# A change to a kernel

A Trainium2 kernel in Tile. Each change is traced through the code before it is run; then its result is given, and at the end why.

## The inputs

From the reference program:

~~~python
D_MODEL = 1024
BATCH = 1
SEQ = 2048
DEPTH = 2
N_A_LAYERS = DEPTH // 2
N_B_LAYERS = DEPTH - N_A_LAYERS
SSM_EXPAND = 2
D_INNER = SSM_EXPAND * D_MODEL
SSM_HEAD_DIM = 64
SSM_HEADS = D_INNER // SSM_HEAD_DIM
SSM_GROUPS = 4
SSM_STATE = 128
CONV_WIDTH = 4
CHUNK = 256
CONV_DIM = D_INNER + 2 * SSM_GROUPS * SSM_STATE
SSM_IN_DIM = D_INNER + CONV_DIM + SSM_HEADS
MLA_HEADS = 16
QK_NOPE = 64
QK_ROPE = 32
V_HEAD = 64
Q_LORA = 384
KV_LORA = 256
ROPE_BASE = 10000.0
Q_BLOCK = 128
MLA_IN_DIM = Q_LORA + MLA_HEADS * V_HEAD
EPS = 1e-6
kernel_name = "yoco_mamba2_mla_hybrid"
~~~

## The kernel

This version passes the check below. Parts that the changes do not touch are left out, as marked.

~~~python
from contextlib import ExitStack, nullcontext
from itertools import zip_longest
import numpy as np
import concourse.bass as bass
import concourse.tile as tile
from concourse import mybir
from concourse._compat import with_exitstack
F32 = mybir.dt.float32
F32R = mybir.dt.float32r
BF16 = mybir.dt.bfloat16
F16 = mybir.dt.float16
I32 = mybir.dt.int32
AF = mybir.ActivationFunctionType
ALU = mybir.AluOpType
AX = mybir.AxisListType
PSUM = bass.MemoryType.PSUM
DRAM = bass.MemoryType.DRAM
P = 128
T = 2048
D = 1024
DI = 2048
G = 4
H = 32
NH = 16
EPS = 1e-6
TB = 512
NB = T // TB
KD = D // P
NEG = -1.0e30
WRAW = 5
WSP = 5
AHEAD = 10
UPS = (0, 1, 2, 3, 6, 4, 5)
SZ = 4
EV0 = ['big', 'Xp', 'big', 'Sp', 'wsp']
EV1 = ['big', 'yT', 'Xp', 'big', 'Sp']
HELD = 3
READY = 8
ORDERED = {mybir.EngineType.PE, mybir.EngineType.DVE, mybir.EngineType.Activation, mybir.EngineType.Pool}
ROOM = 1700, 1300, 900
TURN = 3
MSCALE = 64.0
LIFT = 2.75
MAGIC = 12582912.0
XSCALE = 1024.0
CSCALE = 2048.0
TINY = 2.0 ** -100
TWO_PI = 6.283185307179586
PI_LO = 3.1415925
INV = [
    1.0, 0.5623413324356079, 0.3162277638912201, 0.17782793939113617,
    0.10000000149011612, 0.05623413249850273, 0.03162277489900589, 0.017782794311642647,
    0.009999999776482582, 0.005623413249850273, 0.003162277629598975, 0.0017782794311642647,
    0.0010000000474974513, 0.000562341301701963, 0.0003162277571391314, 0.00017782794020604342,
]
PACKED = (("ident", P), ("triu", P), ("mask", P), ("g0", KD), ("go", 16), ("cw", 96), ("cb", 24),
          ("g1", KD), ("gk", KD), ("gkl", 2), ("gqs", 3), ("inv", 1),
          ("dtb", H), ("ea", H), ("Dsk", H))
PACK = sum(n for _, n in PACKED)
C1, C2, C3 = 6.28125, 1.93500518798828125e-3, 3.01991598196e-7
class Net:
    def __init__(self, tc, a):
        self.tc, self.nc, self.a = tc, tc.nc, a
        self.n = 0
        self.late = ["y", "Xd", "st0", "st1", "y", "Xd", "st2", "st3"]
    def name(self, s):
        self.n += 1
        return f"{s}_{self.n}"
    def t(self, pool, tag, shape, dt=F32, bufs=None):
        return pool.tile(shape, dt, name=self.name(tag), tag=tag, bufs=bufs)
    def mm3(self, out, l_hi, l_lo, r_hi, r_lo, start, stop):
        mm = self.nc.tensor.matmul
        mm(out, l_hi, r_hi, start=start, stop=False)
        mm(out, l_hi, r_lo, start=False, stop=False)
        mm(out, l_lo, r_hi, start=False, stop=stop)
    def sweep(self, nk, banks, weights, product, evacuate):
        ni, w = len(banks), {}
        order = [(k, i) for i in range(ni) for k in (0, 1)]
        order += [(k, i) for k in range(2, nk - 2) for i in range(ni)]
# ... lines 80 to 88 left out
    def split(self, hi, lo, src, scale=None):
        nc = self.nc
        if scale is None:
            nc.scalar.activation(hi, src, AF.Copy)
            nc.vector.tensor_tensor(lo, src, hi.bitcast(F32), ALU.subtract)
        else:
            nc.scalar.activation(hi, src, AF.Copy, scale=scale)
            nc.vector.scalar_tensor_tensor(lo, src, scale, hi.bitcast(F32), ALU.mult, ALU.subtract)
    def pair16(self, hi, lo, src, scale=1.0):
        self.nc.scalar.activation(hi, src, AF.Copy, scale=scale)
        self.nc.vector.scalar_tensor_tensor(lo, src, scale, hi, ALU.mult, ALU.subtract)
    def kept(self, d, k, made, last):
        if k not in made:
            with self.tc.high_priority(AHEAD):
                c = min(2, last - k)
                u = self.t(self.wp, "wsp", [P, c, 2, d.shape[3]], F16, bufs=WSP)
                self.nc.sync.dma_start(u, d[k:k + c].rearrange("k p s c -> p k s c"))
            for j in range(c):
                made[k + j] = u[:, j, 0], u[:, j, 1]
        return made[k]
    def kept_late(self, d):
        with self.tc.high_priority(AHEAD):
            tag = self.late[0]
            self.late = self.late[1:] + self.late[:1]
            u = self.t(self.sp, tag, [P, 2, TB], F16, bufs=1 if tag[:2] == "st" else 2)
            self.nc.sync.dma_start(u, d)
        return u[:, 0], u[:, 1]
    def powers(self, ss, n, up, down):
        v = self.nc.vector
        ps = self.t(self.pp, "tr", [P, TB], bufs=4)
        self.nc.tensor.matmul(ps[:, :n], self.ones, ss, start=True, stop=True)
        x = self.t(self.sm, "pwx", [P, 4])[:, :n]
        v.tensor_scalar(x, ps[:, :n], 1e-30, None, ALU.max)
# ... lines 122 to 129 left out
    def w_in(self, kind, g, k):
        w = self.a["ssm_w_in"][k * P:(k + 1) * P]
        if kind == 0:
            return w[:, DI + DI:DI + DI + 1024].rearrange("p (n q c) -> p n q c", n=2, q=G)[:, :, g, :]
        c0 = (2 - kind) * DI + g * 512
        return w[:, c0:c0 + 512]
    def scan(self, g, kinds, place, hold=False, early=0):
        nc = self.nc
        ss = self.t(self.sm, "ss", [P, 3, 4], bufs=2)
        todo = [(kind, i, 4 if kind == 0 else 2) for kind in kinds for i in range(2 if kind == 0 else 4)]
        def fetch(kind, i, per):
            x, n = place(kind), D // per
            for j in range(per):
                d = x[:, j * n:(j + 1) * n]
                nc.sync.dma_start(d.rearrange("p (n c) -> p n c", n=2) if kind == 0 else d,
                                  self.w_in(kind, g, per * i + j))
                if hold:
                    self.held[kind, g, per * i + j] = d
            return x
        ready = []
        for m, (kind, i, per) in enumerate(todo):
            while len(ready) < min(m + 1 + early, len(todo)):
                ready.append(fetch(*todo[len(ready)]))
            junk = self.t(self.sp, "yt", [P, D], BF16, bufs=2)
            nc.scalar.activation(junk, ready[m], AF.Square, accum_out=ss[:, kind, i:i + 1])
# ... lines 155 to 168 left out
    def settle(self):
        for d, u in self.owed:
            self.nc.sync.dma_start(d, u)
        self.owed = []
    def wpair(self, b, kind, g, k, w):
        if k in w:
            return w.pop(k)
        nc, n = self.nc, 256 if kind == 0 else 512
        with self.tc.high_priority(AHEAD):
            u = self.t(self.wp, "wsp", [P, 2, 2, n], F16, bufs=WSP)
            d = self.wi_d[kind][g, k // 2]
            if b == 0:
                raws = []
                for j in range(2):
                    raw = self.held.pop((kind, g, k + j), None)
                    if raw is None:
                        raw = self.t(self.wp, "wraw", [P, TB], bufs=WRAW)[:, :n]
                        nc.sync.dma_start(raw.rearrange("p (n c) -> p n c", n=2) if kind == 0 else raw,
# ... lines 187 to 214 left out
    def rows_rms(self, tiles, junk, width):
        nc = self.nc
        ms = self.t(self.sm, "ms", [P, 4])
        for i, (x, j) in enumerate(zip(tiles, junk)):
            nc.scalar.activation(j, x, AF.Square, scale=float(width) ** -0.5,
                                 accum_out=ms[:, i:i + 1])
        return self.rsqrt(self.sm, ms[:, :len(tiles)], len(tiles))
    def transposed(self, tiles, k, tag="tr"):
        ps = self.t(self.pp, tag, [P, TB], bufs=4)
        for i, x in enumerate(tiles):
            self.nc.tensor.transpose(ps[:, i * P:(i + 1) * P], x[:, k * P:(k + 1) * P], self.ident)
        return ps
    def constants(self, cp):
        nc, a = self.nc, self.a
        self.pack = cp.tile([P, PACK], F32, name="pack")
        self.idb = cp.tile([P, P], BF16, name="idb")
        self.mk = cp.tile([P, P], BF16, name="mk")
        at = 0
        for name, n in PACKED:
            setattr(self, name, self.pack[:, at:at + n])
            at += n
    def layer_constants(self, cp):
# ... lines 237 to 241 left out
        self.ones_r = cp.tile([P, P], F32R, name="ones")
        self.ones = self.ones_r.bitcast(F32)
        nc.vector.memset(self.ones, 1.0)
        self.halo = cp.tile([P, 24, 3], F32, name="halo")
        nc.vector.memset(self.halo, 0.0)
        self.halfpi = cp.tile([P, 1], F32, name="halfpi")
        nc.vector.memset(self.halfpi, TWO_PI / 4)
        self.wdt = cp.tile([P, KD, 2, H], F16, name="wdt")
        self.up, self.down = (cp.tile([P, G, 3], F32, name=n) for n in ("up", "down"))
        gu = self.t(self.sm, "hs", [P, 53], bufs=1)
        self.gu = gu[:, 0:6 * KD].rearrange("p (g n k) -> p g n k", g=2, n=3)
        self.half = cp.tile([P, G], F32, name="half")
        self.xdown = cp.tile([P, 1], F32, name="xdown")
        self.gou, self.wod = (cp.tile([P, n], F32, name=m) for m, n in (("gou", 16), ("wod", G)))
        self.ku = cp.tile([P, 1], F32, name="ku")
        self.gains = cp.tile([P, 2 * KD + 2 + 3 + 2], F32, name="gains")
        at = 0
# ... lines 259 to 261 left out
        self.mdown = cp.tile([P, 5], F32, name="mdown")
        self.kdown, self.qdown, self.ddown, self.gdown, self.ghalf = (self.mdown[:, i:i + 1] for i in range(5))
        self.dtdown = cp.tile([P, 1], F32, name="dtdown")
# ... lines 265 to 279 left out
        nc.scalar.activation(self.ea, self.ea, AF.Exp)
        nc.vector.tensor_copy(self.idb, self.ident)
        nc.vector.tensor_copy(self.mk, self.mask)
    def layers(self):
        with ExitStack() as ctx:
            tc = self.tc
            early = ExitStack()
            self.hh = early.enter_context(tc.tile_pool(name="hh", bufs=8, side="right"))
            self.wp = ctx.enter_context(tc.tile_pool(name="wp", bufs=4))
            self.sp = ctx.enter_context(tc.tile_pool(name="sp", bufs=2))
            cp = ctx.enter_context(tc.tile_pool(name="fc", bufs=1))
            self.fd = ctx.enter_context(tc.tile_pool(name="fd", bufs=2, space=DRAM))
            self.mamba(cp)
            self.mla(early)
    def mamba(self, cp):
# ... lines 295 to 304 left out
        def later(kind):
            return self.t(self.hh, "hx", [P, D], bufs=4)
        def together(*parts):
            for group in zip_longest(*parts):
                yield
        def beneath(part, *others):
            for _ in part:
                for other in others:
                    next(other, None)
                yield
        def behind(part, n):
            for _ in range(n):
                yield
            yield from part
        hold = self.scan(0, (0,), lambda kind: first.pop(0), True)
        rest = [self.scan(0, (kind,), lambda kind: first.pop(0), True) for kind in (1, 2)]
        ahead = self.scan(1, (0, 1, 2), later)
        for part in (hold, self.prep(0), rest[0], self.steps(0), together(self.xbc(0, 0), rest[1]),
# ... lines 323 to 325 left out
        def thinned(part, n):
            for m, _ in enumerate(part):
                yield
                if m % n == n - 1:
                    yield
        background = thinned(self.second_weights(), 2)
        for n, (b, g) in enumerate(items):
            parts, total = [], 0
            if n:
                parts.append(self.outp(*items[n - 1]))
                total += 8
            turned = fresh = iter(())
            if g == G - 2:
                fresh = thinned(self.rows_in(b + 1, self.a["x"][(b + 1) * TB:(b + 2) * TB] if b + 1 < NB
                                             else self.h_d[0:TB]), 1)
                parts[-1] = beneath(parts[-1], fresh)
                turned = behind(self.fill(b + 1), 2)
            if n + 1 < len(items):
                beside = iter(())
                if b == 0 and g < 2:
                    beside = self.scan(g + 2, (0, 1, 2), later, early=2)
                elif b == 1:
                    beside = thinned(self.out_power(g), 1)
                elif b:
                    beside = background
                parts += [beneath(self.xbc(*items[n + 1]), beside, fresh),
                          beneath(self.zgate(*items[n + 1]), beside, turned)]
                if b < 2 or (b, g) == (NB - 1, G - 2):
# ... lines 354 to 358 left out
            if g == G - 2:
                parts.append(turned)
                total += 2
                if b + 1 < NB:
                    parts.append(self.steps(b + 1))
                    total += 1
            scan, done, step = self.ssd(b, g), 0, 0
            for part in parts:
                for _ in part:
                    step += 1
                    while done * total < 20 * step and done < 20:
                        next(scan, None)
                        done += 1
            for _ in scan:
                pass
        self.tail = self.outp(*items[-1])
    def second_weights(self):
# ... lines 376 to 378 left out
        def make(todo):
            raws = []
            for m, (src, gain, d) in enumerate(todo):
# ... lines 382 to 391 left out
                yield
        def rows(w, k, c0, n):
            return w[k * P:(k + 1) * P, c0:c0 + n]
        w_in = a["mla_w_in"]
# ... lines 396 to 445 left out
    def second_powers(self):
        nc, v, a = self.nc, self.nc.vector, self.a
        ss, first = self.t(self.sm, "hs", [P, 53], bufs=1), (0, 4, 13, 21, 45)
        def rows(w, k, c0, n):
            return w[k * P:(k + 1) * P, c0:c0 + n]
        pieces = [(rows(a["kv_w_up"], k, c * TB, TB), self.gkl[:, k:k + 1], ((0, 0, TB),))
# ... lines 452 to 458 left out
        at, raws = list(first), []
# ... lines 460 to 492 left out
        for gain, made, i in ((self.gkl, self.gklu, 0), (self.gqs, self.gqu, 1), (self.gk, self.gku, 2),
                              (self.g1, self.g1u, 3)):
# ... lines 495 to 514 left out
    def prep(self, b):
        xs = self.xn.pop(b)
        self.xT[b] = []
        for k in range(KD):
            ps = self.transposed(xs, k)
            u = self.t(self.xq, "xT", [P, 2, TB], F16, bufs=8)
            self.pair16(u[:, 0, :], u[:, 1, :], ps, XSCALE)
            self.xT[b].append(u)
            if k % 4 == 3:
                yield
    def rows_in(self, b, src, tag="hx"):
        nc = self.nc
        for at in (0, 2 * P):
# ... lines 528 to 540 left out
    def fill(self, b):
        self.xT[b] = []
        for k in range(KD):
            u = self.t(self.xq, "xT", [P, 2, TB], F16, bufs=8)
            self.nc.sync.dma_start_transpose(u, self.xp_d[b][:, k * 2 * P:(k + 1) * 2 * P])
            self.xT[b].append(u)
            yield
# ... lines 548 to 550 left out
        for kind, chans, tag, bufs in ((0, [16 + g, 20 + g], "BC", 4), (1, [4 * g + j for j in range(4)], "xs", 8)):
            banks, made = [self.t(self.pp, "mm", [P, TB], bufs=4) for _ in chans], {}
            def weights(k):
                return self.wpair(b, kind, g, k, made)
            def product(bank, k, i, w, start, stop):
                s = slice(i * P, (i + 1) * P)
                self.mm3(bank, w[0][:, s], w[1][:, s], xT[k][:, 0, :], xT[k][:, 1, :], start, stop)
# ... lines 558 to 576 left out
        banks, out, made = [self.t(self.pp, "mm", [P, TB], bufs=4) for _ in range(4)], [], {}
        def weights(k):
            return self.wpair(b, 2, g, k, made)
        def product(bank, k, i, w, start, stop):
            s = slice(i * P, (i + 1) * P)
            self.mm3(bank, xT[k][:, 0, s], xT[k][:, 1, s], *w, start, stop)
        def evacuate(bank, i):
            sz = self.t(self.sp, "sz", [P, TB], bufs=SZ)
            nc.scalar.activation(sz, bank, AF.Tanh, scale=self.half[:, g:g + 1])
            nc.vector.scalar_tensor_tensor(sz, sz, 1.0, bank, ALU.add, ALU.mult)
            out.append(sz)
        yield from self.sweep(KD, banks, weights, product, evacuate)
        self.sz[b, g] = out
    def rows_out(self, g, n, j):
        r0 = g * 512 + j * P
        return self.a["ssm_w_out"][r0:r0 + P, n * TB:(n + 1) * TB]
# ... lines 593 to 645 left out
            def weights(j):
                return self.w_out(b, g, n, j, made)
            def product(bank, j, i, w, start, stop):
                self.mm3(bank, yT[i][:, 0, j, :], yT[i][:, 1, j, :], *w, start, stop)
            def evacuate(bank, i):
                hv = hs[i][:, n * 512:(n + 1) * 512]
                nc.vector.scalar_tensor_tensor(hv, bank, rr[:, i:i + 1], hv, ALU.mult, ALU.add)
# ... lines 653 to 656 left out
    def steps(self, b):
# ... lines 658 to 672 left out
        def tmp(tag):
            return self.t(self.sp, tag, [P, P])
        def b4(x):
            return x.unsqueeze(1).to_broadcast([P, 4, H])
        def v4(x):
            return x.rearrange("p (c h) -> p c h", c=4)
# ... lines 679 to 706 left out
        d = self.fd.tile([P, P], F32, name=self.name("cumT"), tag="cumT")
# ... lines 708 to 710 left out
    def ssd(self, b, g):
# ... lines 712 to 717 left out
        def v8(x):
            return x.rearrange("p (h d) -> p h d", h=8)
        def pair(tag, n, bufs):
            return self.t(self.sp, tag, [P, 2, n], F32R, bufs=bufs)
        def halves(u, x):
            act(u[:, 0], x, AF.Copy)
            nc.gpsimd.tensor_tensor(u[:, 1], x, u[:, 0].bitcast(F32), ALU.subtract)
            return u
        def turn(y):
            ps = self.t(self.pp, "tr", [P, TB], bufs=4)
            for j in range(4):
                nc.tensor.transpose(ps[:, j * P:(j + 1) * P], y[:, j * P:(j + 1) * P], self.ident)
            u = self.t(self.sp, "yT", [P, 2, 4, P], F16 if b else F32R, bufs=4)
            (self.pair16 if b else self.split)(u[:, 0], u[:, 1], ps.rearrange("p (j t) -> p j t", j=4))
            self.yT[b, g].append(u)
# ... lines 733 to 735 left out
        for c in range(4):
            s = slice(c * P, (c + 1) * P)
            h0 = c * H + g * 8
            def heads(x):
                return x[:, h0:h0 + 8].unsqueeze(2).to_broadcast([P, 8, 64])
            first = b == 0 and c == 0
            last = b == NB - 1 and c == 3
            def between():
                pi = self.t(self.pp, "tr", [P, TB], bufs=4)
                self.mm3(pi, Ct[:, 0], Ct[:, 1], old[:, 0], old[:, 1], True, True)
                t = self.t(self.sp, "yt", [P, TB], bufs=2)
                v.tensor_tensor(v8(t), v8(pi), heads(ecum), ALU.mult)
                return t
            E = self.t(self.sp, "big", [P, D], bufs=2).rearrange("p (h t) -> p h t", h=8)
# ... lines 750 to 758 left out
            CB = self.t(self.sp, "CB", [P, P], bufs=2)
# ... lines 760 to 798 left out
            junk = self.t(self.sp, "yt", [P, TB], bufs=2)
            act(junk, y, AF.Square, scale=0.5 * 512.0 ** -0.5, accum_out=ms[:, c:c + 1])
            if b:
                e = self.t(self.sm, "pwe", [P, 1], I32)
# ... lines 803 to 805 left out
            yield
            if b == 1 and c:
                yield
            if not last:
                pst = self.t(self.pp, "tr", [P, TB], bufs=4)
                self.mm3(pst, Bt[:, 0], Bt[:, 1], Xp[:, 0], Xp[:, 1], True, True)
                if first:
                    st = self.state[g] = self.t(self.sp, f"st{g}", [P, TB], bufs=1)
# ... lines 814 to 818 left out
                if c < 3:
                    old = halves(pair("Sp", TB, 1), st)
            if b:
                act(y, y, AF.Copy, scale=pw[:, c:c + 1])
            yield
            ready.append(y)
        turn(ready.pop(0))
        yield
        r = self.rsqrt(self.sm, ms, 4)
# ... lines 828 to 834 left out
    def ev(self, dt=F32R):
        self.evs = self.evs[1:] + self.evs[:1]
        tag = self.evs[0]
        if tag == "wsp":
            return self.t(self.wp, tag, [P, 2, TB], dt, bufs=WSP)
        bufs = {"big": 2, "yT": 4}.get(tag, 1)
        return self.t(self.sp, tag, [P, 2, TB], dt, bufs=bufs)
    def mla(self, early):
        def go(part, n=99):
            for _ in range(n):
                if next(part, self) is self:
                    break
        for b in range(NB):
            last = b == NB - 1
            fresh = iter(()) if last else self.rows_in(NB + b + 1, self.h_d[(b + 1) * TB:(b + 2) * TB],
                                                       "hs" if b == 1 else "hx")
            go(fresh, 1)
            tables = self.rope_tables(b)
            self.evs = EV0 if b == 0 else EV1
            kv = self.mla_kv_down(b, tables)
            go(kv, 1)
            go(fresh, 1)
            cq = self.mla_cq(b)
            go(cq, 1)
            go(fresh, 1)
            go(kv)
            go(fresh, 1)
            self.qT = []
            up = self.mla_up(b, tables)
            main = self.mla_gate(b, 0) if b else self.tail
            for n in range(8):
                go(main, 1)
                go(up, 3 if last else 2)
                go(fresh, 1)
                if n == 2 and b:
                    go(cq)
            go(main)
# ... lines 872 to 877 left out
            for n in range(8):
                go(main, 1)
                go(up, 1)
                go(after, 3 if last else 1)
                if last and n == 0:
                    self.load_vq()
            go(main)
            go(up)
            go(after)
            self.xT.pop(NB + b)
            if b == NB - 2:
                early.close()
                self.open_heads()
    def rope_tables(self, b):
# ... lines 892 to 900 left out
        for c in (C1, C2, C3):
            v.scalar_tensor_tensor(ang, k, -c, ang, ALU.mult, ALU.add)
        v.tensor_scalar(ang, ang, PI_LO, -PI_LO, ALU.min, ALU.max)
        cos = self.t(self.sp, "sz", [P, TB], bufs=4)
        v.scalar_tensor_tensor(cos, ang, -1.0, ang, ALU.mult, ALU.max)
# ... lines 906 to 908 left out
    def rope(self, p1, p2, cos, sin, d1, d2, n, t0, scale=1.0):
        nc, v = self.nc, self.nc.vector
        for pa, fa, pb, fb, op, d in ((p1, cos, p2, sin, ALU.subtract, d1), (p1, sin, p2, cos, ALU.add, d2)):
            x = self.t(self.sp, "cacc", [P, TB], bufs=2)
            y = self.t(self.sp, "craw", [P, TB], bufs=3)
            v.tensor_tensor(x[:n], pa[:n], fa[:n], ALU.mult)
            v.tensor_tensor(y[:n], pb[:n], fb[:n], ALU.mult)
            v.tensor_tensor(x[:n], x[:n], y[:n], op)
            u = self.ev(F16)
            self.pair16(u[:n, 0, :], u[:n, 1, :], x[:n], scale)
            nc.gpsimd.dma_start(d[:, :, t0:t0 + TB], u[:n])
    def token_gemm(self, xT, w, width, tag):
        banks = [self.t(self.pp, tag, [P, TB], bufs=4) for _ in range(4)]
        for k in range(KD):
            u = w(k)
            for i in range(4):
                s = slice(i * P, (i + 1) * P)
                self.mm3(banks[i][:, :width], xT[k][:, 0, s], xT[k][:, 1, s],
                         u[0][:, :width], u[1][:, :width], k == 0, k == KD - 1)
        return banks
    def latent(self, banks, width, total, down):
        nc = self.nc
        raw = [self.t(self.sp, "xs", [P, TB], bufs=8) for _ in range(4)]
        for i in range(4):
            nc.scalar.activation(raw[i][:, :total], banks[i][:, :total], AF.Copy, scale=down)
        nrm = [x[:, :width] for x in raw]
        r = self.rows_rms(nrm, [self.t(self.sp, "yt", [P, D], BF16, bufs=2)[:, :width] for _ in raw], width)
        for i in range(4):
            nc.vector.tensor_scalar(nrm[i], nrm[i], r[:, i:i + 1], None, ALU.mult)
        return nrm, raw
    def turned(self, nrm, scale, tag):
        out = []
        for k in range(nrm[0].shape[1] // P):
            ps = self.transposed(nrm, k)
            u = self.t(self.sp, tag, [P, 2, TB], F16, bufs=4)
            self.pair16(u[:, 0], u[:, 1], ps, scale)
            out.append((u[:, 0], u[:, 1]))
        return out
    def mla_kv_down(self, b, tables):
        nc, made = self.nc, {}
        banks = self.token_gemm(self.xT[NB + b], lambda k: self.kept(self.wd_d, k, made, KD), 288, "mm")
        nrm, raw = self.latent(banks, 256, 288, self.ddown)
        yield
# ... lines 952 to 959 left out
    def mla_cq(self, b):
        made = {}
        banks = self.token_gemm(self.xT[NB + b], lambda k: self.kept(self.wq_d, k, made, KD), 384, "tr")
        nrm, _ = self.latent(banks, 384, 384, self.gdown)
        yield
        self.qT += self.turned(nrm, XSCALE, "yT")
    def mla_gate(self, b, n):
        nc, v, xT, t0, made = self.nc, self.nc.vector, self.xT[NB + b], b * TB, {}
        banks = [self.t(self.pp, "mm" if n == 0 else "tr", [P, TB], bufs=4) for _ in range(4)]
        def weights(k):
            return self.kept_late(self.wg_d[n][k]) if b + n else self.kept(self.wg_d[n], k, made, KD)
        def product(bank, k, i, w, start, stop):
            s = slice(i * P, (i + 1) * P)
            self.mm3(bank, w[0][:, s], w[1][:, s], xT[k][:, 0, :], xT[k][:, 1, :], start, stop)
        def evacuate(bank, i):
            sz = self.t(self.sp, "xs", [P, TB], bufs=8)
            nc.scalar.activation(sz, bank, AF.Tanh, scale=self.ghalf)
            v.scalar_tensor_tensor(sz, sz, 1.0, bank, ALU.add, ALU.mult)
            r0 = n * 512 + i * P
            (nc.sync if b == NB - 1 else nc.gpsimd).dma_start(self.gate_d[r0:r0 + P, t0:t0 + TB], sz)
        yield from self.sweep(KD, banks, weights, product, evacuate)
    def mla_up(self, b, tables):
        nc, cT, t0 = self.nc, self.cT, b * TB
        def bank(tag):
            return self.t(self.pp, tag, [P, TB], bufs=4)
        def chan(xT, u, i, tag):
            ps, s = bank(tag), slice(i * P, (i + 1) * P)
            for k, x in enumerate(xT):
                self.mm3(ps, u[k][0][:, s], u[k][1][:, s], x[0], x[1], k == 0, k == len(xT) - 1)
            return ps
        def out(ps, d, scale):
            u = self.ev(F16)
            self.pair16(u[:, 0, :], u[:, 1, :], ps, scale)
            nc.gpsimd.dma_start(d[:, :, t0:t0 + TB], u)
        def groups():
            for n in UPS:
                made, nk = {}, 2 if n < 4 else 3
                yield n, [self.kept(self.wu_d[n], k, made, nk) for k in range(nk)]
        todo = groups()
        ahead = next(todo)
        while ahead:
            (n, w), ahead = ahead, next(todo, None)
            qT = self.qT
            for i in range(2 if n == 6 else 4):
                r0 = n % 2 * 512 + i * P
                if n < 2:
                    out(chan(cT, w, i, "tr"), self.kn_d[r0:r0 + P], self.kdown)
                elif n < 4:
                    ps, s = bank("tr"), slice(i * P, (i + 1) * P)
                    for k in range(2):
# ... lines 1010 to 1013 left out
                    c0 = (n - 2) * 1024
                    nc.gpsimd.dma_start(self.v_d[t0 + i * P:t0 + (i + 1) * P, c0:c0 + 1024], u)
                elif n < 6:
                    out(chan(qT, w, i, "mm"), self.qn_d[r0:r0 + P], self.qdown)
                else:
                    self.rope(chan(qT, w, i, "mm"), chan(qT, w, i + 2, "mm"), *tables, self.q1_d[i * P:(i + 1) * P],
                              self.q2_d[i * P:(i + 1) * P], P, t0, self.qdown)
                yield
    def open_heads(self):
        nc = self.nc
        self.tail = ExitStack()
        self.hp = self.tail.enter_context(
            self.tc.tile_pool(name="hp", bufs=2, side="right", reuse_waits="tile"))
# ... lines 1027 to 1030 left out
        for i in range(2):
            at = 2 * T + T // P * 130
            Q = self.quer[0, i] = kv[i][0:98, at:at + 2 * TB].rearrange("p (s t) -> p s t", s=2)
            self.fill_q(Q, 0, i)
            nc.gpsimd.memset(self.keys[i][96:98, 0, :], MSCALE)
            nc.gpsimd.memset(self.vals[i][:, :, 128:130], 1.0)
        self.load_k(0, 0, NB - 1)
    def load_vq(self):
        self.load_k(0, NB - 1, NB)
        self.load_v(0)
    def load_k(self, h, lo, hi):
        nc, ts, K = self.nc, slice(lo * TB, hi * TB), self.keys[h % 2]
        nc.sync.dma_start(K[0:64, :, ts], self.kn_d[h * 64:(h + 1) * 64, :, ts])
        nc.sync.dma_start(K[64:96, :, ts], self.kr_d[:, :, ts])
    def load_v(self, h):
        V = self.vals[h % 2]
        self.nc.sync.dma_start(V[:, :, 0:128], self.v_d[:, h * P:(h + 1) * P].rearrange("(k p) d -> p k d", p=P))
    def load_q(self, h, n):
        Q = self.quer[h, n] = self.t(self.xq, "xT", [98, 2, TB], F16, bufs=8)
        self.fill_q(Q, h, n)
    def fill_q(self, Q, h, n):
        nc, ts = self.nc, slice(n * TB, (n + 1) * TB)
        nc.sync.dma_start(Q[0:64], self.qn_d[h * 64:(h + 1) * 64, :, ts])
        nc.sync.dma_start(Q[64:80], self.q1_d[h * 16:(h + 1) * 16, :, ts])
        nc.sync.dma_start(Q[80:96], self.q2_d[h * 16:(h + 1) * 16, :, ts])
    def load_wo(self, k):
        raw = self.t(self.wo, "wr", [P, 2, TB], bufs=4)
        self.nc.sync.dma_start(raw.rearrange("p n c -> p (n c)"), self.a["mla_w_out"][k * P:(k + 1) * P, :])
        self.wraw.append(raw)
    def attention(self):
        with ExitStack() as ctx:
            self.wo = self.tail.enter_context(self.tc.tile_pool(name="wo", bufs=1, side="right", reuse_waits="tile"))
            self.wraw = []
            sp = ctx.enter_context(self.tc.tile_pool(name="asp", bufs=2, reuse_waits="tile"))
            self.ap = ctx.enter_context(self.tc.tile_pool(name="ap", bufs=2, space=PSUM, reuse_waits="tile"))
            with self.tc.manual_schedule(engines=ORDERED):
                self.heads(sp)
    def cuts(self, qb, j):
        kv = qb * TB + (j + 1) * P
        return [(at, min(TB, kv - at)) for at in range(0, kv, TB)]
    def raise_fence(self, fence):
        self.nc.gpsimd.memset(fence[:, :TB], -LIFT)
        self.nc.gpsimd.tensor_scalar(fence[:, TB:], self.mk, -LIFT, None, ALU.add)
        return fence
    def peaks(self, s, Q, K, fence, junk, peak, i, j, last):
        w = K.shape[1]
        self.nc.tensor.matmul(s[:, :w], Q[0:96], K[0:96], start=True, stop=True)
        at = TB + P - w if last else 0
        self.nc.vector.tensor_tensor_reduce(
            junk[:, :w], s[:, :w], fence[:, at:at + w], -1.0 / MSCALE, peak[:, i - 1, j:j + 1] if i else 3.0e38,
            ALU.add, ALU.min, accum_out=peak[:, i, j:j + 1])
    def part_peaks(self, e, u):
        nc = self.nc
        nc.scalar.activation(u[:, 0:4], e, AF.Copy)
        nc.gpsimd.tensor_tensor(u[:, 4:8], e, u[:, 0:4], ALU.subtract)
    def rows(self, n, u, r, Q):
        self.nc.vector.transpose(r, u)
        self.nc.sync.dma_start(self.m_d[n], r)
        if Q is not None:
            self.set_rows(n, Q)
    def set_rows(self, n, Q):
        rows = self.m_d[n].rearrange("(g r) q -> r g q", r=32)
        for k in range(2):
            self.nc.sync.dma_start(Q[96 + k:97 + k, 0, :].rearrange("p (j g q) -> p j g q", j=4, q=32),
                                   rows[4 * k:4 * k + 4].unsqueeze(0))
    def first_maxima(self):
        nc = self.nc
        late, misc = (self.t(self.sp, "xs", [P, 2, TB], BF16, bufs=8) for _ in range(2))
        Q2, junk = late[0:96, 0].bitcast(F16), late[:, 1]
        misc = misc.rearrange("p s t -> p (s t)")
        fence = self.raise_fence(misc[:, 0:TB + P])
        at = TB + P
        turned = misc[:, at:at + 96].bitcast(F16)
        rT = misc[:, at + 96:at + 192].bitcast(F16)
        peak = misc[:, at + 192:at + 288].bitcast(F32).rearrange("p (n i j) -> p n i j", n=3, i=4)
        nc.gpsimd.memset(turned, 0.0)
        ts = slice(2 * TB, 3 * TB)
        nc.sync.dma_start(Q2[0:64], self.qn_d[0:64, 0, ts])
        nc.sync.dma_start(Q2[64:80], self.q1_d[0:16, 0, ts])
        nc.sync.dma_start(Q2[80:96], self.q2_d[0:16, 0, ts])
        K = self.keys[0]
        for n in range(3):
            Q = Q2 if n == 2 else self.quer[0, n][:, 0]
            for j in range(4):
                parts = self.cuts(n, j)
                for i, (c0, w) in enumerate(parts):
                    s = self.t(self.pp, "mm", [P, TB], bufs=4)
                    self.peaks(s, Q[:, j * P:(j + 1) * P], K[:, 0, c0:c0 + w], fence, junk, peak[:, n], i, j,
                               i == len(parts) - 1)
                    if j < 3 or i < len(parts) - 1:
                        yield
            u, r = (x[:, 32 * n:32 * n + 32] for x in (turned, rT))
            self.part_peaks(peak[:, n, n], u)
            self.rows(n, u, r, self.quer[0, n] if n < 2 else None)
            yield
    def heads(self, sp):
        nc, v, act, mm = self.nc, self.nc.vector, self.nc.scalar.activation, self.nc.tensor.matmul
        keys, vals, quer = self.keys, self.vals, self.quer
        turned = [self.t(sp, f"nm{i}", [P, 32], F16, bufs=1) for i in range(3)]
        for u in turned:
            nc.gpsimd.memset(u, 0.0)
        fence = self.raise_fence(self.t(sp, "fence", [P, TB + P], BF16, bufs=1))
        for n in range(2, 5):
            self.load_q(n // NB, n % NB)
        self.set_rows(2, quer[0, 2])
        jobs = [(h, qb) for h in range(NH) for qb in range(NB)]
        chunks, ends, cols = [], [], [0]
        for n, (h, qb) in enumerate(jobs):
            for j in range(4):
                parts = self.cuts(qb, j)
                for i, (c0, w) in enumerate(parts):
                    chunks.append((n, j, i, c0, w, i == len(parts) - 1))
                    cols.append(cols[-1] + w + 2 * P)
            ends.append(len(chunks))
        duos = [(n, kb) for n, (h, qb) in enumerate(jobs) for kb in range(0, 4 * qb + 4, 2)]
        due = [cols[ends[duos[min(i + (READY if i > 8 else 3), len(duos) - 1)][0]]] for i in range(len(duos))]
        for i in range(len(duos) - 2, -1, -1):
            n, kb = duos[i + 1]
            left = kb - 4 * jobs[n][1]
            due[i] = max(due[i], due[i + 1] - (ROOM[0] if left < 0 else ROOM[1 + left // 2]))
        peak, outs, pairs = {}, {}, {}
        def bank():
            return self.t(self.ap, "s", [P, TB], bufs=6)
        def maxima(n, j, i, c0, w, last):
            h, qb = jobs[n]
            if (j, i) == (0, 0):
                peak[n] = self.t(sp, "mx", [P, 4, 4], bufs=4)
                if n + 2 < len(jobs):
                    self.load_q(*jobs[n + 2])
            Q, K, qs = quer[h, qb], keys[h % 2], slice(j * P, (j + 1) * P)
            junk = self.t(sp, "junk", [P, TB], BF16, bufs=1)
            self.peaks(bank(), Q[:, 0, qs], K[:, 0, c0:c0 + w], fence, junk, peak[n], i, j, last)
            if last and j == 3:
                u, e, Q = turned[n % 3], peak.pop(n)[:, i], quer[h, qb]
                given[n] = [(step[0] + 1, lambda: self.part_peaks(e, u)),
                            (step[0] + 4, lambda: self.rows(n, u, self.t(sp, "rT", [P, 32], F16, bufs=2), Q))]
        def scores(n, kb):
            h, qb = jobs[n]
            if kb == 0:
                give(n + 1)
            Q, K = quer[h, qb], keys[h % 2]
            x = self.t(sp, "x", [P, 2 * TB], bufs=4)
            u = self.t(sp, "PTs", [P, 2, 2 * TB], F16, bufs=HELD + 2)
            held.append((n, kb, u))
            ends = []
            for b in range(2):
                j = max(kb + b - 4 * qb, 0)
                ks, c = slice((kb + b) * P, (kb + b + 1) * P), slice(j * P, TB)
                s = bank()[:, c]
                mm(s, K[0:98, 0, ks], Q[0:98, 0, c], start=True, stop=False)
                mm(s, K[0:96, 0, ks], Q[0:96, 1, c], start=False, stop=False)
                mm(s, K[0:96, 1, ks], Q[0:96, 0, c], start=False, stop=kb < 4 * qb)
                if kb >= 4 * qb:
                    mm(s[:, 0:P], self.mk, self.idb, start=False, stop=True)
                o = x[:, TB:2 * TB - j * P] if b else x[:, c]
                act(o, s, AF.Exp)
                ends.append(j * P)
                if b == 0:
                    yield
            at, end = ends[0], 2 * TB - ends[1]
            act(u[:, 0, at:end], x[:, at:end], AF.Copy)
            if made == len(chunks):
                lows(u, x, at, TB, v)
                lows(u, x, TB, end, nc.gpsimd)
            elif kb < 4 * qb:
                lows(u, x, at, end, nc.gpsimd)
            else:
                fresh.append((u, x, at, end, v))
        def lows(u, x, at, end, engine):
            cut = [at, TB, end] if engine is nc.gpsimd and at < TB else [at, end]
            for a, b in zip(cut, cut[1:]):
                engine.tensor_tensor(u[:, 1, a:b], x[:, a:b], u[:, 0, a:b], ALU.subtract)
        def values(n, kb, u):
            h, qb = jobs[n]
            V = vals[h % 2]
            if kb == 0:
                outs[n] = self.t(self.ap, "o", [P, 4, P], bufs=2)
            for b in range(2):
                k = kb + b
                jj = max(k - 4 * qb, 0)
                for j in range(jj, 4):
                    o = outs[n][:, j]
                    at = TB + (j - jj) * P if b else j * P
                    hi, lo = u[:, 0, at:at + P], u[:, 1, at:at + P]
                    mm(o[:, 0:64], hi, V[:, k, 0:64], start=k == 0 and j == 0, stop=False, skip_group_check=True)
                    mm(o[:, 0:65], hi, V[:, k, 64:129], start=False, stop=False, skip_group_check=True)
                    mm(o[:, 0:65], lo, V[:, k, 64:129], start=False, stop=k == 4 * qb + j, skip_group_check=True)
                if b == 0:
                    yield
            if kb == 4 * qb + 2:
                finish(n)
            if kb == 4 * NB - 2 and h + 2 < NH:
                self.load_k(h + 2, 0, NB)
                self.load_v(h + 2)
        def finish(n):
            h, qb = jobs[n]
            O = outs.pop(n)
            ri = self.t(sp, "ri", [P, 4], bufs=2)
            v.reciprocal(ri, O[:, :, 64])
            if (h // 2, qb) not in pairs:
                pairs[h // 2, qb] = self.t(sp, "Op", [P, 2, 4, P], F16, bufs=6)
            o = self.t(sp, "On", [P, 4, 64], bufs=3)
            v.tensor_tensor(o, O[:, :, 0:64], ri.unsqueeze(2).to_broadcast([P, 4, 64]), ALU.mult)
            hi, lo = (pairs[h // 2, qb][:, m, :, h % 2 * 64:(h % 2 + 1) * 64] for m in range(2))
            def parts():
                act(hi, o, AF.Copy)
                nc.gpsimd.tensor_tensor(lo, o, hi, ALU.subtract)
            later.append((step[0] + 2, parts))
            if h % 2:
                later.append((step[0] + TURN + 1, lambda: turn(h, qb)))
        def turn(h, qb):
            o = self.t(sp, "Os", [P, 2, TB], F16, bufs=2)
            nc.sync.dma_start_transpose(o.rearrange("p m (j t) -> p (m j) t", j=4),
                                        pairs.pop((h // 2, qb)).rearrange("p m j c -> p (m j c)"))
            whole = self.t(sp, "Of", [P, TB], bufs=2)
            later.append((step[0] + 2, lambda: nc.gpsimd.tensor_tensor(whole, o[:, 0], o[:, 1], ALU.add)))
            later.append((step[0] + 3, lambda: store(h, qb, whole)))
        def store(h, qb, o):
            r0 = (h // 2) * P
            done = nc.sync.dma_start(self.o_d[r0:r0 + P, qb * TB:(qb + 1) * TB], o)
            if h == NH - 3:
                with self.tc.issue_after(done.ins):
                    self.load_wo(qb)
        step, later, held, fresh, made, given = [0], [], [], [], ends[2], {}
        self.load_k(1, 0, NB)
        self.load_v(1)
        def give(upto, by=None):
            for n in sorted(given):
                while given[n] and (n < upto or by is not None and given[n][0][0] <= by):
                    given[n].pop(0)[1]()
                if given[n]:
                    break
                del given[n]
        def waiting():
            give(0, step[0])
            for at, f in list(later):
                if at <= step[0]:
                    later.remove((at, f))
                    f()
        def some(due):
            nonlocal made
            while cols[made] < due:
                maxima(*chunks[made])
                made += 1
        for i, (n, kb) in enumerate(duos):
            step[0] = i
            old, base = fresh[:], cols[made]
            fresh.clear()
            first = scores(n, kb)
            second = values(*held.pop(0)) if len(held) > HELD - 1 and i >= HELD else iter(())
            next(first, None)
            some(base + (due[i] - base) // 4)
            next(second, None)
            some(base + (due[i] - base) // 2)
            next(first, None)
            some(base + (due[i] - base) * 3 // 4)
            while old:
                lows(*old.pop(0))
            next(second, None)
            waiting()
            some(due[i])
        while fresh:
            lows(*fresh.pop(0))
        while held:
            step[0] += 1
            for _ in values(*held.pop(0)):
                pass
            waiting()
        while later:
            step[0] += 1
            waiting()
    def back(self):
        nc, a, v, hp = self.nc, self.a, self.nc.vector, self.hp
        with ExitStack() as ctx:
            sp = ctx.enter_context(self.tc.tile_pool(name="bsp", bufs=2, reuse_waits="tile"))
            self.sp = sp
            us = self.t(self.sm, "us", [P, KD])
            nc.sync.dma_start(us, self.us_d.rearrange("(k p) -> p k", p=P))
            W = []
            def weights(k):
                if 2 <= k < 6:
                    W.append(self.t(self.wo, "W", [P, 2, 2, TB], F32R, bufs=4))
                elif k % 2 == 0:
                    pair = self.t(hp, f"K{k // 6}", [P, 2, 2, 2, TB], F32R, bufs=1)
                    W.extend((pair[:, 0], pair[:, 1]))
                hi, lo = W[k][:, :, 0], W[k][:, :, 1]
                nc.scalar.activation(hi, self.wraw[k], AF.Copy)
                v.tensor_tensor(lo, self.wraw[k], hi.bitcast(F32), ALU.subtract)
                if k + 4 < KD:
                    self.load_wo(k + 4)
            def gated(b, k):
                early = b == 0 and k < 2
                ts, rows = slice(b * TB, (b + 1) * TB), slice(k * P, (k + 1) * P)
                if early:
                    s = self.t(self.xq, "xT", [P, 2, TB], bufs=8)
                else:
                    s = self.t(sp, "os", [P, 2, TB], bufs=3)
                o, gt = s[:, 0], s[:, 1]
                nc.sync.dma_start(o, self.o_d[rows, ts])
                nc.sync.dma_start(gt, self.gate_d[rows, ts])
                v.scalar_tensor_tensor(o, o, us[:, k:k + 1], gt, ALU.mult, ALU.mult)
                u = self.t(self.xq, "xT", [P, 2, TB], F32R, bufs=8) if early else \
# ... lines 1333 to 1335 left out
            def bank(n):
                return self.t(self.pp, ("mm", "tr")[n], [P, TB], bufs=4)
            def products(ps, u, k, i, n):
                s = slice(i * P, (i + 1) * P)
                self.mm3(ps, u[:, 0, s], u[:, 1, s], W[k][:, n, 0], W[k][:, n, 1], k == 0, k == KD - 1)
            def residual(h, ps, n):
                hv = h[:, n * 512:(n + 1) * 512]
                v.tensor_tensor(hv, hv, ps, ALU.add)
            def final(b, tiles, at):
                r = self.rows_rms(tiles, [self.t(sp, "junk", [P, D], BF16, bufs=2) for _ in tiles], D)
                for i, h in enumerate(tiles):
                    r0 = b * TB + (at + i) * P
                    v.scalar_tensor_tensor(h, h, r[:, i:i + 1], gf, ALU.mult, ALU.mult)
                    nc.sync.dma_start(a["out"][r0:r0 + P, :], h)
            def rows(b):
                hs = [self.t(sp, "h", [P, D], bufs=5) for _ in range(4)]
                for i in range(4):
                    r0 = b * TB + i * P
                    nc.sync.dma_start(hs[i], self.h_d[r0:r0 + P, :])
                return hs
            banks = {(n, i): bank(n) for n in range(2) for i in range(4)}
            for k in range(KD):
# ... lines 1358 to 1362 left out
                if k == 2:
                    gf = sp.tile([P, D], F32, name="gf")
                    nc.sync.dma_start(gf, a["g_final"].partition_broadcast(P))
            hs = rows(0)
            for b in range(1, NB):
                oT = []
# ... lines 1369 to 1375 left out
                oT += [gated(b, k) for k in range(6, KD)]
                hs = rows(b)
                if b < NB - 1:
                    for n in range(2):
# ... lines 1380 to 1384 left out
            for i, h in enumerate(hs):
# ... lines 1386 to 1396 left out
                r = self.rsqrt(self.sm, ms[:, 0:1], 1)
                lo, hi, r0 = h[:, :512], h[:, 512:], (NB - 1) * TB + i * P
                nc.scalar.activation(lo, lo, AF.Copy, scale=r)
                nc.sync.dma_start(a["out"][r0:r0 + P, :512], lo)
                v.scalar_tensor_tensor(hi, hi, r, gf[:, 512:], ALU.mult, ALU.mult)
                nc.sync.dma_start(a["out"][r0:r0 + P, 512:], hi)
    def run(self):
        tc = self.tc
        with ExitStack() as whole:
            cp = whole.enter_context(tc.tile_pool(name="const", bufs=1))
            dp = whole.enter_context(tc.tile_pool(name="dram", bufs=1, space=DRAM))
            banks = ExitStack()
            self.pp = banks.enter_context(tc.tile_pool(name="pp", bufs=4, space=PSUM, reuse_waits="tile"))
            self.sm = whole.enter_context(tc.tile_pool(name="sm", bufs=4))
            self.constants(cp)
            self.h_d = dp.tile([T, D], F32, name="h_d")
            self.gate_d = dp.tile([D, T], F32, name="gate_d")
            self.o_d = dp.tile([D, T], F32, name="o_d")
            self.xp_d = [dp.tile([TB, 2 * D], F16, name=f"xp{b}_d") for b in range(2 * NB)]
            self.m_d = dp.tile([NH * NB, P, 32], F16, name="m_d")
            self.qn_d = dp.tile([1024, 2, T], F16, name="qn_d")
            self.q1_d = dp.tile([256, 2, T], F16, name="q1_d")
            self.q2_d = dp.tile([256, 2, T], F16, name="q2_d")
            self.kn_d = dp.tile([1024, 2, T], F16, name="kn_d")
            self.kr_d = dp.tile([32, 2, T], F16, name="kr_d")
            self.v_d = dp.tile([T, 2048], F16, name="v_d")
            self.wd_d = dp.tile([KD, P, 2, 288], F16, name="wd_d")
            self.wq_d = dp.tile([KD, P, 2, 384], F16, name="wq_d")
            self.wg_d = [dp.tile([KD, P, 2, TB], F16, name=f"wg{n}_d") for n in range(2)]
            self.wu_d = [dp.tile([2 if n < 4 else 3, P, 2, TB], F16, name=f"wu{n}_d") for n in range(7)]
            self.us_d = dp.tile([1024], F32, name="us_d")
            self.wi_d = [dp.tile([G, KD // 2, P, 2, 2, n], F16, name=f"wi{i}_d") for i, n in enumerate((256, 512, 512))]
            self.wo_d = dp.tile([G, 2, 2, P, 2, 2, TB], F16, name="wo_d")
            self.xq = whole.enter_context(tc.tile_pool(name="xq", bufs=8, side="right"))
# ... lines 1431 to 1433 left out
            self.pp = banks.enter_context(tc.tile_pool(name="pe", bufs=4, space=PSUM, reuse_waits="tile"))
# ... lines 1435 to 1437 left out
def layout(x, positions, g_pre, ssm_w_in, ssm_conv_w, ssm_conv_b, ssm_dt_bias, ssm_A_log, ssm_D,
           ssm_g_out, ssm_w_out, kv_g_in, kv_w_down, kv_g_latent, kv_w_up, mla_w_in, mla_g_q,
           mla_w_uq, mla_w_out, g_final):
    def cols(v):
        return np.asarray(v).reshape(-1, P).T
# ... lines 1443 to 1445 left out
    pack = {
        "ident": np.eye(P, dtype=np.float32),
        "triu": (i[:, None] <= i[None, :]).astype(np.float32),
        "mask": np.where(i[:, None] >= i[None, :], 0.0, NEG).astype(np.float32),
        "inv": np.tile(np.array(INV, np.float32), P // 16)[:, None],
# ... lines 1451 to 1453 left out
        "dtb": np.tile(np.asarray(ssm_dt_bias), (P, 1)), "ea": np.tile(np.asarray(ssm_A_log), (P, 1)),
        "Dsk": np.tile(np.asarray(ssm_D), (P, 1)),
# ... lines 1456 to 1468 left out
def kernel(**inputs):
    import concourse.bacc as bacc
    from concourse.bass_utils import run_bass_kernel_spmd
    arrays = layout(**inputs)
    nc = bacc.Bacc("TRN2", target_bir_lowering=False, num_devices=1)
    aps = {}
    for k, v in arrays.items():
        aps[k] = nc.dram_tensor(f"in_{k}_dram", v.shape, mybir.dt.from_np(v.dtype), kind="ExternalInput").ap()
    aps["out"] = nc.dram_tensor("out_0_dram", (T, D), F32, kind="ExternalOutput").ap()
    with tile.TileContext(nc) as tc:
        Net(tc, aps).run()
    r = run_bass_kernel_spmd(nc, [{f"in_{k}_dram": v for k, v in arrays.items()}], core_ids=[0])
    return r.results[0]["out_0_dram"].reshape(1, T, D)
~~~

## The check

Each version is built for the chip and then run in the instruction-level simulator with its race detector on. The run must end, and the outputs must be finite and agree with the reference within bounds. A version can fail by a data race, a semaphore race, a deadlock, NaN or inf, wrong values, a read of memory that it has not written, or a refusal by the build. The simulator fills memory that was never written with NaN and refuses most reads of bytes that still belong to an earlier tile. Tile gives a tile its slot at its first write; tiles of one tag take their slots in the order in which the code first writes them, while other ready work may be reordered; a deadlock over slots is found when the kernel is built. The race detector takes semaphore waits and drains, with what follows from them, as order. Queue order serves between TensorE's matmuls and transposes, except in the row-tile case below; on another engine it does not order a compute instruction's write after an earlier compute instruction's read, whatever the distance. It also counts as data races, when nothing orders them, two engines on one PSUM bank and 32-partition quadrant, reads included; two matmuls from different row tiles of one tiling mode into one bank and quadrant; and two Pool instructions in which different Q7 cores both read or both write the same 16 partitions, the cores being counted from each operand's start partition. A wait on an engine's compute instruction covers its earlier compute instructions. Most reads of SBUF or PSUM bytes last written under another tensor's name are refused, padding included.

## Change 1, to the kernel above

~~~diff
--- before.py
+++ after.py
@@ -1130,6 +1130,8 @@
         for u in turned:
             nc.gpsimd.memset(u, 0.0)
         fence = self.raise_fence(self.t(sp, "fence", [P, TB + P], BF16, bufs=1))
+        keep = self.t(sp, "keep", [P, P], bufs=1)
+        nc.gpsimd.tensor_scalar(keep, self.triu, 3.0e38, None, ALU.mult)
         for n in range(2, 5):
             self.load_q(n // NB, n % NB)
         self.set_rows(2, quer[0, 2])
@@ -1179,26 +1181,35 @@
                 s = bank()[:, c]
                 mm(s, K[0:98, 0, ks], Q[0:98, 0, c], start=True, stop=False)
                 mm(s, K[0:96, 0, ks], Q[0:96, 1, c], start=False, stop=False)
-                mm(s, K[0:96, 1, ks], Q[0:96, 0, c], start=False, stop=kb < 4 * qb)
-                if kb >= 4 * qb:
-                    mm(s[:, 0:P], self.mk, self.idb, start=False, stop=True)
+                mm(s, K[0:96, 1, ks], Q[0:96, 0, c], start=False, stop=True)
                 o = x[:, TB:2 * TB - j * P] if b else x[:, c]
                 act(o, s, AF.Exp)
                 ends.append(j * P)
                 if b == 0:
                     yield
             at, end = ends[0], 2 * TB - ends[1]
+            if kb >= 4 * qb:
+                cut(x, at)
+                fresh.append((u, x, at, end))
+                return
             act(u[:, 0, at:end], x[:, at:end], AF.Copy)
             if made == len(chunks):
                 lows(u, x, at, TB, v)
                 lows(u, x, TB, end, nc.gpsimd)
-            elif kb < 4 * qb:
+            else:
                 lows(u, x, at, end, nc.gpsimd)
+        def cut(x, at):
+            v.tensor_tensor(x[:, at:at + P], x[:, at:at + P], keep, ALU.min)
+        def diagonal(u, x, at, end):
+            act(u[:, 0, at:end], x[:, at:end], AF.Copy)
+            if made == len(chunks):
+                lows(u, x, at, TB, v)
+                lows(u, x, TB, end, nc.gpsimd)
             else:
-                fresh.append((u, x, at, end, v))
+                lowest.append((u, x, at, end, v))
         def lows(u, x, at, end, engine):
-            cut = [at, TB, end] if engine is nc.gpsimd and at < TB else [at, end]
-            for a, b in zip(cut, cut[1:]):
+            to = [at, TB, end] if engine is nc.gpsimd and at < TB else [at, end]
+            for a, b in zip(to, to[1:]):
                 engine.tensor_tensor(u[:, 1, a:b], x[:, a:b], u[:, 0, a:b], ALU.subtract)
         def values(n, kb, u):
             h, qb = jobs[n]
@@ -1251,6 +1262,7 @@
             if h == NH - 3:
                 with self.tc.issue_after(done.ins):
                     self.load_wo(qb)
+        lowest = []
         step, later, held, fresh, made, given = [0], [], [], [], ends[2], {}
         self.load_k(1, 0, NB)
         self.load_v(1)
@@ -1278,19 +1290,24 @@
             fresh.clear()
             first = scores(n, kb)
             second = values(*held.pop(0)) if len(held) > HELD - 1 and i >= HELD else iter(())
+            for job in old:
+                cut(job[1], TB)
             next(first, None)
+            while old:
+                diagonal(*old.pop(0))
             some(base + (due[i] - base) // 4)
             next(second, None)
             some(base + (due[i] - base) // 2)
             next(first, None)
             some(base + (due[i] - base) * 3 // 4)
-            while old:
-                lows(*old.pop(0))
+            while lowest:
+                lows(*lowest.pop(0))
             next(second, None)
             waiting()
             some(due[i])
-        while fresh:
-            lows(*fresh.pop(0))
+        for job in fresh:
+            cut(job[1], TB)
+            diagonal(*job)
         while held:
             step[0] += 1
             for _ in values(*held.pop(0)):
~~~

### Trace

1. The diff, hunk by hunk.
- Hunk 1: new tile `keep` (pool `asp`, [128,128] fp32, bufs=1), written on GpSimd from `self.triu`.
- Hunk 2: the mask matmul `mm(s[:, 0:P], self.mk, self.idb, ...)` into PSUM tag "s" is removed and the third matmul always stops. Diagonal duos call `cut(x, at)`, queue a 4-tuple in `fresh` and return. `cut` and `diagonal` are new, and the local list in `lows` is renamed `to`. Tags touched: "x" (bufs=4) and "PTs" (bufs=5).
- Hunk 3: new list `lowest`.
- Hunk 4: the main loop runs `cut(job[1], TB)`, then `diagonal`, then drains `lowest`. The tail runs `cut` and `diagonal`.

2. `keep`: legality and content. GpSimd reads `self.triu`, a slice of `pack` in SBUF, and writes SBUF, so no PSUM is involved. `pack` lives in pool `const`, entered on `whole`, so it is alive during attention. The load of `pack` is in lines left out. From `layout`, `triu[p,q] = 1` where p <= q, so `keep` is 3.0e38 or 0.0, and 3.0e38 is below the fp32 maximum of about 3.4e38. Its Pool neighbour before it is `tensor_scalar(fence[:, TB:], self.mk, ...)`. Both start at partition 0 with 128 partitions, so each Q7 core keeps its own 16 partitions. Growth is 512 bytes per partition, and the total cannot be formed.

3. Is the triangle the right way round? `mm(s, K[.., ks], Q[.., c])` puts keys on partitions and queries on columns. The old mask added `mk.T`, that is `mask[q,k]`, which is 0 where q >= k. `keep[k,q]` is large where k <= q, the same set. An exponential is non-negative, so `min(x, 0)` gives exactly 0, and `min(x, 3e38)` leaves x unchanged.

4. Do the cuts fall on the diagonal blocks? The old mask covered the first 128 columns of `s` for both b.
- kb = 4qb: b=0 has j=0 and writes `x[:, 0:512]`, diagonal 0:128, at=0. b=1 has j=1 and writes `x[:, 512:896]`, diagonal 512:640, end=896.
- kb = 4qb+2: b=0 has j=2 and writes `x[:, 256:512]`, at=256, diagonal 256:384. b=1 has j=3 and writes `x[:, 512:640]`, end=640.

`cut(x, at)` and `cut(x, TB)` cover exactly these blocks, and every byte was written by an Exp of the same tile. The copy range `at:end` is 0:896 or 256:640, fully written.

5. The removed matmul. The group is now start on the first matmul and stop on the third, all on the same slice `s`. The first carries `start=True`, so the later two accumulate. The Trainium skill, "PSUM — Partial Sum Buffer", states that `last_mm` has no observable effect. The waits that go with the removed instruction are TensorE's on the writers of `mk` and `idb`, which no remaining matmul in `scores` reads. The Exp now depends on the third matmul, the last writer of `s`.

6. The loop by hand. Duos for h=0: i=0 is (n0,kb0), i=1 is (n0,kb2), both diagonal. Then i=2,3 are (n1,kb0),(n1,kb2), plain, and i=4,5 are (n1,kb4),(n1,kb6), diagonal.
- i=0: `old` is empty. Two Exps into x0, `cut(x0,0)`, and `fresh` takes the job. u0 is unwritten.
- i=1: `cut(x0,512)`; the first Exp of x1; `diagonal` copies u0[:,0,0:896] and queues `lowest`; the second Exp, `cut(x1,256)`; `lows` on Vector writes u0[:,1,0:896].
- i=2: `cut(x1,512)`; `diagonal` writes the high half of u1; the second `next(first)` writes u2; then the low half of u1.
- i=3: `held` has 3 entries before the generator starts, so `values` pops duo 0.

`values` of duo i is traced at step i+3, and both halves of its `u` are traced by step i+1. `values` reads at most `TB + (j - jj) * P + P`, which is 896 for jj=1 and 640 for jj=3, inside `end`.

7. Slots. "PTs" first writes come in the order u0 (step 1), u1 (step 2, early), u2 (step 2, late), u3 (step 3), u4 (step 5), u5 (step 6). u5 needs u0's slot, whose last readers are traced at step 3. In general u(i) is first written at step i or i+1, and u(i-5) is last read at step i-2. For "x", x(i) is last read at step i+1 and its slot is next needed at step i+4. `keep` has one tile. No slot wait points forward in program order, so the manual schedule has no cycle here.

8. The tail. The last duo is (n63,kb14), diagonal. `due[-1] = cols[ends[63]] = cols[len(chunks)]`, and `some(due[i])` ends the last step, so `made == len(chunks)`. The tail's `diagonal` therefore runs `lows(u, x, 256, 512, v)` and `lows(u, x, 512, 640, nc.gpsimd)` directly. On the GpSimd call `at < TB` is false, so `to = [512, 640]`. Nothing is left in `lowest`. Inside the loop, `lowest` is filled and drained in the same step. The low half of the last `u` is written before `while held`.

9. Ordering of the new accesses. `cut` is a Vector read and write of bytes that ScalarE wrote, followed by a ScalarE Copy and by Vector or GpSimd subtracts. All are accesses through pool tiles outside any critical section, traced producer first, so Tile places the semaphores for the cross-engine and same-engine dependencies. `cut(job[1], TB)` precedes `diagonal` in both the loop and the tail, so the Copy sees both cuts. Both SBUF inputs of `cut` start at partition 0, so the different-quadrant hang that the Trainium skill describes in "VectorE: DVE Perf Modes" cannot arise. `cut` touches no PSUM. Among its Vector neighbours, `peaks` shares nothing with it and `lows` shares only `x`, in tracked order.

10. Names. `cut`, `diagonal` and `lowest` are bound before the loop first calls `scores`. `fresh` holds `(u, x, at, end)`, so `job[1]` is `x`. `lowest` holds five items, matching `lows`.

11. Can the unmasked Exp overflow? `peaks` computes `min(-(s + fence)/MSCALE)` with the causal fence, and rows 96 and 97 of K hold `MSCALE`. The argument of Exp is therefore score minus allowed maximum plus 2.75. On a forbidden entry the score can exceed the allowed maximum, most of all for query 0, which has one allowed key. fp32 Exp overflows near 88.7, so the gap must pass about 86. Queries and keys come from rms-normalised latents, which makes such a gap unlikely, but the input distribution is not printed. A large finite value is zeroed by `cut` before the F16 Copy, so the F16 range of 65504 is never met. An inf would also become 0 under `min`, though it would sit in `x` for a time.

12. Weighing. No fault is certain. The mask geometry matches (steps 3, 4), each `u` is complete before `values` (steps 6, 8), and the slots are acyclic (step 7). Two faults remain possible. The first met would be a space refusal over 512 bytes at build time, and the likelier is a transient inf from the unmasked Exp if the scores are very large. The riskiest new access is the delayed `act(u[:, 0, at:end], x[:, at:end], AF.Copy)` on unmasked exponentials, closed by `cut(job[1], TB)` and `cut(x, at)` being traced before it. The version is expected to pass.

Verdict before the run: it passes the check (chance of passing: 75 in 100).

### Result

The version produced NaN or inf.

~~~text
NonfiniteError: dt.float32@s_4115_21760_set:[[512, 128], [1, 512]]_acted has 139 nonfinite elements, 0.21209716796875%
~~~

## Trying a fix

Step 11 found this. The message's `s_4115` is a `bank()` tile, and 139 of its 128 x 512 elements are the 0.2121 percent, nonfinite as acted on by `act(o, s, AF.Exp)`. The repair must bound forbidden scores before Exp, since both cuts come later.

~~~diff
--- before.py
+++ after.py
@@ -1183,4 +1183,6 @@
                 mm(s, K[0:96, 0, ks], Q[0:96, 1, c], start=False, stop=False)
                 mm(s, K[0:96, 1, ks], Q[0:96, 0, c], start=False, stop=True)
+                if kb >= 4 * qb:
+                    v.tensor_scalar(s[:, 0:P], s[:, 0:P], 64.0, None, ALU.min)
                 o = x[:, TB:2 * TB - j * P] if b else x[:, c]
                 act(o, s, AF.Exp)
~~~

Forbidden entries lie only in `s[:, 0:P]` of diagonal blocks. Capped at 64 they give at most about 6.2e27, finite, and `cut` still zeroes them. Allowed arguments stay near 2.75 or below, so none changes. The new Vector access of PSUM is fp32 and lies between the third matmul and Exp, in tracked order. No tile is added. The remaining risk is a later fault that the early stop hid. Chance of passing: 88 in 100.

The patched version passed the check.

The run confirms that bounding `s[:, 0:P]` before Exp removes the overflow and that the delayed cuts, `diagonal` and `lowest` pass with it. It does not prove the patched version on a chip, where it was not run. The patch cures the fault: a forbidden score can no longer make Exp overflow. It gives up the direct step from the third matmul to Exp on diagonal blocks, where Exp now also waits for Vector. Plain blocks hold no forbidden entries and need no cap.

## Why change 1 failed

A nonfinite activation result stops the run at once, before `cut`; this rule comes from the message. Before the change the mask matmul added `NEG = -1.0e30` to the forbidden scores in PSUM, so Exp gave 0 there.

On a chip likely only the checker objects, since `cut` overwrites those entries before any Copy reads them (not run).

The trace in hindsight. Step 11 reached the mechanism and the right threshold, then set it aside: "Queries and keys come from rms-normalised latents, which makes such a gap unlikely". It assumed moderate scores without checking. The latents still pass through gains and up-projection weights (`kv_w_up`, `mla_w_uq`), so normalisation alone does not bound the scores. The premise is also too wide: `self.latent(banks, 256, 288, self.ddown)` normalises only the first 256 of 288 columns, and the other 32, likely the rotary part of the keys, stay unnormalised there. The size of the inputs is not printed. The code does hint at large scores: the maximum is divided by `MSCALE = 64.0` and kept as an F16 pair by `part_peaks`.

Step 11 also noted that an inf "would sit in `x` for a time" without treating that as a failure, though NaN or inf on the way counts. Step 5 checked the accumulation flags and the waits lost with the matmul, not the bound on Exp's argument. Step 12 did list the transient inf as the likelier of two possible faults, yet it expected a pass and named the delayed Copy as the riskiest access, when the risk lay earlier, at `act(o, s, AF.Exp)`. The space refusal that it also listed did not occur: the patched version keeps `keep` and passes. The patched version also bears out the indices and slot counts of steps 3, 4, 6, 7 and 8.

To carry over. When a causal mask moves from before Exp to after it, check which entries the subtracted maximum covers. If it covers only allowed keys, the subtraction sets no bound on Exp's argument for forbidden entries, and a later zeroing does not save a run that stops at the first inf.
